# A change to a kernel

A Trainium2 kernel in Tile. Each change is traced through the code before it is run; then its result is given, and at the end why.

## The inputs

From the reference program:

~~~python
D_MODEL = 1024
BATCH = 1
SEQ = 512
DEPTH = 1
EPS = 1e-6
D_FF = 2816
FFN_RES_WEIGHT = 0.5
CONV_DIM = D_MODEL
CONV_K = 3
GLA_HEADS = 4
GLA_DK = D_MODEL // 2 // GLA_HEADS
GLA_DV = D_MODEL // GLA_HEADS
GLA_QK = GLA_HEADS * GLA_DK
GLA_V = GLA_HEADS * GLA_DV
GATE_RANK = 16
GATE_TAU = 16.0
CHUNK = 64
IN_SIZES = (CONV_DIM, CONV_DIM, CONV_DIM, GLA_QK, GLA_QK, GLA_V, GATE_RANK, GLA_V, D_MODEL, D_MODEL)
IN_COLS = sum(IN_SIZES)
SPLIT_POINTS = tuple(int(s) for s in np.cumsum(IN_SIZES)[:-1])
kernel_name = 'hybrid_conv_gla_macaron_block'
_drawn_inputs = setup_inputs
def setup_inputs(seed: int = 0) -> dict:
    key = jax.random.key(seed)
    ks = jax.random.split(key, 20)
    f32 = jnp.float32
    def nrm(k, shape, fan_in):
        return jax.random.normal(k, shape, f32) * (fan_in ** -0.5)
    def gain(k, shape):
        return 1.0 + 0.02 * jax.random.normal(k, shape, f32)
    L = DEPTH
    return {
        'x': jax.random.normal(ks[0], (BATCH, SEQ, D_MODEL), f32),
        'norm_ffn1_g': gain(ks[1], (L, D_MODEL)),
        'ffn1_w_gu': nrm(ks[2], (L, D_MODEL, 2 * D_FF), D_MODEL),
        'ffn1_w_down': nrm(ks[3], (L, D_FF, D_MODEL), D_FF),
        'norm_mix_g': gain(ks[4], (L, D_MODEL)),
        'w_in': nrm(ks[5], (L, D_MODEL, IN_COLS), D_MODEL),
        'conv_w': nrm(ks[6], (L, CONV_K, CONV_DIM), CONV_K),
        'gate_w_up': nrm(ks[7], (L, GATE_RANK, GLA_QK), GATE_RANK),
        'gate_b': 0.1 * jax.random.normal(ks[8], (L, GLA_QK), f32),
        'gla_norm_g': gain(ks[9], (L, GLA_V)),
        'w_out_conv': nrm(ks[10], (L, CONV_DIM, D_MODEL), CONV_DIM),
        'w_out_gla': nrm(ks[11], (L, GLA_V, D_MODEL), GLA_V),
        'w_o': nrm(ks[12], (L, D_MODEL, D_MODEL), D_MODEL),
        'norm_ffn2_g': gain(ks[13], (L, D_MODEL)),
        'ffn2_w_gu': nrm(ks[14], (L, D_MODEL, 2 * D_FF), D_MODEL),
        'ffn2_w_down': nrm(ks[15], (L, D_FF, D_MODEL), D_FF),
        'final_norm_g': gain(ks[16], (D_MODEL,)),
    }
def setup_inputs(seed=0):
    import zlib
    import numpy as np
    out = dict(_drawn_inputs(seed))
    spreads = {}
    factors = {'norm_ffn1_g': 4.843,
     'norm_mix_g': 2.903,
     'gate_b': 4.974,
     'gla_norm_g': 101.154,
     'norm_ffn2_g': 36.029,
     'final_norm_g': 23.427}
    for name, (base, spread) in spreads.items():
        noise = np.random.default_rng([zlib.crc32(name.encode()), seed]).standard_normal(out[name].shape)
        drawn = base * np.exp(spread * noise) if base else spread * noise
        out[name] = __import__('jax').numpy.asarray(drawn.astype(out[name].dtype))
    for name, factor in factors.items():
        out[name] = (out[name] * factor).astype(out[name].dtype)
    return out
~~~

## The kernel

This version passes the check below.

~~~python
from contextlib import ExitStack
import concourse.bass as bass
import concourse.tile as tile
from concourse import mybir
from concourse.masks import make_identity
from concourse._compat import with_exitstack
F32 = mybir.dt.float32
F32R = mybir.dt.float32r
I32 = mybir.dt.int32
AF = mybir.ActivationFunctionType
ALU = mybir.AluOpType
P = 128
S = 512
D = 1024
KD = D // P
DFF = 2816
KF = DFF // P
HEADS = 4
DK = 128
DV = 256
RANK = 16
CH = 64
NCH = S // CH
NTB = S // P
EPS = 1e-6
TAU = 16.0
CB, CC, CU, QO, KO, VO = 0, 1024, 2048, 3072, 3584, 4096
GL, RO, GA, GB = 5120, 5136, 6160, 7184
V_G1, V_GM, V_G2, V_GLA, V_CONV, V_GB = 0, 8, 16, 24, 32, 56
NVEC = 60
WARM = 12
def k_parts(kt):
    return [(k0, min(8, kt - k0)) for k0 in range(0, kt, 8)]
def single(mat, kt, col):
    return [(mat, k0, nk, (col,), P) for k0, nk in k_parts(kt)]
def group(mat, kt, cols):
    return [(mat, k0, 2, tuple(cols), P) for k0 in range(0, kt, 2)]
def wide(mat, kt, col):
    return [(mat, k0, 2, (col,), 512) for k0 in range(0, kt, 2)]
def full(mat, kt):
    return [(mat, k, 1, (0,), 1024) for k in range(kt)]
def weight_plan():
    plan = []
    def ffn(up, down, last=False):
        plan.extend(group(up, KD, (0, DFF, P, DFF + P)))
        for f in range(2, KF):
            plan.extend(single(up, KD, f * P))
            plan.extend(single(up, KD, DFF + f * P))
        if last:
            plan.extend(full(down, KF))
            return
        plan.extend(group(down, KF, (0, P, 2 * P, 3 * P)))
        for d in range(4, KD):
            plan.extend(single(down, KF, d * P))
    ffn("ffn1_w_gu", "ffn1_w_down")
    plan.extend(group("w_in", KD, (QO, KO, QO + P, KO + P)))
    plan.extend(wide("w_in", KD, VO))
    for h in (2, 3):
        plan.extend(single("w_in", KD, QO + h * P))
        plan.extend(single("w_in", KD, KO + h * P))
    plan.extend(wide("w_in", KD, VO + 512))
    for j in range(KD):
        for c in (CC, CU, CB):
            plan.extend(single("w_in", KD, c + j * P))
    for j in range(KD):
        plan.extend(single("w_in", KD, RO + j * P))
    for d in range(KD):
        plan.extend(single("w_in", KD, GA + d * P))
        plan.extend(single("w_out_conv", KD, d * P))
    for d in range(KD):
        plan.extend(single("w_in", KD, GB + d * P))
        plan.extend(single("w_out_gla", KD, d * P))
    plan.extend(group("w_o", KD, (0, P, 2 * P, 3 * P)))
    for d in range(4, KD):
        plan.extend(single("w_o", KD, d * P))
    ffn("ffn2_w_gu", "ffn2_w_down", last=True)
    return plan
PLAN = weight_plan()
def unit_cols(u):
    return u[2] * len(u[3]) * u[4]
class Weights:
    def __init__(self, nc, pools, wdram, ahead):
        self.nc = nc
        self.raw, self.hi, self.lo = pools
        self.w = wdram
        self.ahead = ahead
        self.issued = 0
        self.taken = 0
        self.off = 0
        self.ready = []
    def issue(self):
        nc = self.nc
        u = PLAN[self.issued]
        n = unit_cols(u)
        raw = self.raw.tile([P, 1024], F32, tag="raw", name=f"raw{self.issued}")
        nc.sync.dma_start(
            raw[:, :n], self.w[self.off : self.off + P * n].rearrange("(p n) -> p n", p=P)
        )
        h = self.hi.tile([P, 1024], F32R, tag="wh", name=f"wh{self.issued}")
        l = self.lo.tile([P, 1024], F32R, tag="wl", name=f"wl{self.issued}")
        nc.scalar.copy(h[:, :n], raw[:, :n])
        nc.vector.tensor_tensor(
            out=l[:, :n], in0=raw[:, :n], in1=h[:, :n].bitcast(F32), op=ALU.subtract
        )
        self.off += P * n
        self.issued += 1
        self.ready.append((h, l))
    def take(self, unit):
        assert PLAN[self.taken] == unit, (PLAN[self.taken], unit)
        while self.issued < len(PLAN) and self.issued <= self.taken + self.ahead:
            self.issue()
        self.taken += 1
        return self.ready.pop(0)
@with_exitstack
def block_kernel(ctx: ExitStack, tc: tile.TileContext, xT, vecs, gf, gup, wgl, wts, out):
    nc = tc.nc
    cpool = ctx.enter_context(tc.tile_pool(name="cpool", bufs=1))
    wraw = ctx.enter_context(tc.tile_pool(name="wraw", bufs=4))
    whi = ctx.enter_context(tc.tile_pool(name="whi", bufs=3))
    wlo = ctx.enter_context(tc.tile_pool(name="wlo", bufs=3))
    tp = ctx.enter_context(tc.tile_pool(name="tp", bufs=58))
    ps = ctx.enter_context(tc.tile_pool(name="ps", bufs=6, space=bass.MemoryType.PSUM))
    pa = ctx.enter_context(tc.tile_pool(name="pa", bufs=2, space=bass.MemoryType.PSUM))
    cnt = [0]
    def T(dtype=F32):
        cnt[0] += 1
        return tp.tile([P, S], dtype, tag="t", name=f"t{cnt[0]}")
    def MM():
        cnt[0] += 1
        return ps.tile([P, S], F32, tag="mm", name=f"mm{cnt[0]}")
    def AUX():
        cnt[0] += 1
        return pa.tile([P, S], F32, tag="aux", name=f"aux{cnt[0]}")
    W = Weights(nc, (wraw, whi, wlo), wts, 2)
    ones = cpool.tile([P, P], F32, tag="ones", name="ones")
    nc.gpsimd.memset(ones, 1.0)
    warm = AUX()
    for i in range(WARM):
        nc.tensor.matmul(warm[:, :P], ones, ones, start=True, stop=True)
    vec = cpool.tile([P, NVEC], F32, tag="vec", name="vec")
    nc.sync.dma_start(vec, vecs)
    x = [T() for k in range(KD)]
    for k in range(KD):
        nc.sync.dma_start(x[k], xT[k])
        if k % 2 == 0:
            W.issue()
    xh = [cpool.tile([P, S], F32R, tag=f"xh{k}", name=f"xh{k}") for k in range(KD)]
    xl = [cpool.tile([P, S], F32R, tag=f"xl{k}", name=f"xl{k}") for k in range(KD)]
    ident = cpool.tile([P, P], F32, tag="ident", name="ident")
    make_identity(nc, ident)
    ones_r = cpool.tile([P, P], F32R, tag="ones_r", name="ones_r")
    nc.gpsimd.tensor_copy(ones_r, ones)
    maskf = cpool.tile([P, P], F32, tag="maskf", name="maskf")
    mask = cpool.tile([P, P], I32, tag="mask", name="mask")
    nc.gpsimd.memset(maskf, 1.0)
    nc.gpsimd.affine_select(
        out=maskf, in_=maskf, pattern=[[1, P]], compare_op=ALU.is_ge, fill=0.0,
        base=0, channel_multiplier=-1,
    )
    nc.gpsimd.tensor_copy(mask, maskf)
    upad = []
    for i in range(2):
        u = cpool.tile([P, S + 2], F32, tag=f"upad{i}", name=f"upad{i}")
        nc.gpsimd.memset(u[:, :2], 0.0)
        upad.append(u)
    gl_raw = cpool.tile([P, KD, RANK], F32, tag="glraw", name="gl_raw")
    nc.sync.dma_start(gl_raw, wgl)
    gl_w = cpool.tile([P, KD, 3, 2 * RANK], F32R, tag="glw", name="gl_w")
    def mm3(o, wh, wl, ah, al, first, last):
        nc.tensor.matmul(o, wh, ah, start=first, stop=False)
        nc.tensor.matmul(o, wh, al, start=False, stop=False)
        nc.tensor.matmul(o, wl, ah, start=False, stop=last)
    def mm_single(mat, kt, col, ah, al):
        o = MM()
        for u in single(mat, kt, col):
            h, l = W.take(u)
            for i in range(u[2]):
                k = u[1] + i
                mm3(o, h[:, i * P : (i + 1) * P], l[:, i * P : (i + 1) * P],
                    ah[k], al[k], k == 0, k == kt - 1)
        return o
    def mm_group(mat, kt, cols, ah, al, extra=None):
        o = [MM() for _ in cols]
        n = len(cols)
        for u in group(mat, kt, cols):
            h, l = W.take(u)
            for i in range(u[2]):
                k = u[1] + i
                for c in range(n):
                    s = (i * n + c) * P
                    mm3(o[c], h[:, s : s + P], l[:, s : s + P], ah[k], al[k],
                        k == 0, k == kt - 1)
                if extra is not None:
                    extra(k)
        return o
    def mm_wide(mat, kt, col, ah, al):
        o = [MM() for _ in range(NTB)]
        for u in wide(mat, kt, col):
            h, l = W.take(u)
            for i in range(u[2]):
                k = u[1] + i
                wh = h[:, i * 512 : (i + 1) * 512]
                wl = l[:, i * 512 : (i + 1) * 512]
                for t in range(NTB):
                    a = ah[k][:, t * P : (t + 1) * P]
                    b = al[k][:, t * P : (t + 1) * P]
                    nc.tensor.matmul(o[t], a, wh, start=k == 0, stop=False)
                    nc.tensor.matmul(o[t], a, wl, start=False, stop=False)
                    nc.tensor.matmul(o[t], b, wh, start=False, stop=k == kt - 1)
        return o
    def split(v):
        h = T(F32R)
        l = T(F32R)
        nc.scalar.copy(h, v)
        nc.vector.tensor_tensor(out=l, in0=v, in1=h.bitcast(F32), op=ALU.subtract)
        return h, l
    class Norm:
        def __init__(self, goff):
            self.goff = goff
            self.acc = cpool.tile([P, S], F32, tag="acc", name=f"acc{goff}")
        def add(self, k):
            g = vec[:, self.goff + k : self.goff + k + 1]
            nc.scalar.activation(xh[k], x[k], AF.Copy, scale=g)
            nc.vector.scalar_tensor_tensor(
                out=xl[k], in0=x[k], scalar=g, in1=xh[k].bitcast(F32),
                op0=ALU.mult, op1=ALU.subtract,
            )
            if k == 0:
                nc.scalar.activation(self.acc, x[k], AF.Square)
            else:
                sq = T()
                nc.scalar.activation(sq, x[k], AF.Square)
                nc.gpsimd.tensor_tensor(out=self.acc, in0=self.acc, in1=sq, op=ALU.add)
        def finish(self):
            return rstd_rows([self.acc], D)[0]
    def rstd_rows(accs, width):
        n = len(accs)
        cnt[0] += 1
        i = cnt[0]
        def small(tag):
            t = cpool.tile([P, HEADS * 16], F32, tag=tag, name=f"{tag}{i}")
            return t[:, : 16 * n]
        v, s, r, q = small("st_v"), small("st_s"), small("st_r"), small("st_q")
        for a, acc in enumerate(accs):
            h, l = split(acc)
            st = AUX()
            nc.tensor.matmul(st, ones_r, h, start=True, stop=False)
            nc.tensor.matmul(st, ones_r, l, start=False, stop=True)
            t = T()
            nc.vector.transpose(t, st)
            nc.vector.tensor_scalar(
                out=v[:, 16 * a : 16 * (a + 1)],
                in0=t.rearrange("p (b c) -> p b c", c=32)[:, :, 0],
                scalar1=1.0 / width, scalar2=EPS, op0=ALU.mult, op1=ALU.add)
        newton_rsqrt(r, v, s, q)
        rows = []
        for a in range(n):
            t = T()
            nc.vector.tensor_copy(
                t.rearrange("p (b c) -> p b c", c=32),
                r[:, 16 * a : 16 * (a + 1)].unsqueeze(2).to_broadcast([P, 16, 32]))
            row = cpool.tile([P, S], F32, tag="row", name=f"row{i}") if n == 1 else T()
            nc.vector.transpose(row, t)
            rows.append(row)
        return rows
    def newton_rsqrt(r, v, s, q):
        nc.scalar.activation(s, v, AF.Sqrt)
        nc.vector.reciprocal(s, s)
        nc.vector.tensor_tensor(out=q, in0=s, in1=s, op=ALU.mult)
        nc.vector.tensor_tensor(out=q, in0=q, in1=v, op=ALU.mult)
        nc.vector.tensor_scalar(out=q, in0=q, scalar1=-0.5, scalar2=1.5,
                                op0=ALU.mult, op1=ALU.add)
        nc.vector.tensor_tensor(out=r, in0=s, in1=q, op=ALU.mult)
    def mul(out_, a, b, eng=None):
        (eng or nc.vector).tensor_tensor(out=out_, in0=a, in1=b, op=ALU.mult)
    def ffn(up, down, norm, nxt):
        hid_h, hid_l = [], []
        def pair(gp, up_):
            s = T()
            mul(s, gp, row)
            nc.scalar.activation(s, s, AF.Silu)
            mul(s, up_, s)
            h, l = split(s)
            hid_h.append(h)
            hid_l.append(l)
        o = mm_group(up, KD, (0, DFF, P, DFF + P), xh, xl)
        row = norm.finish()
        half = cpool.tile([P, S], F32, tag="hrow", name=f"hrow{norm.goff}")
        nc.scalar.activation(half, row, AF.Copy, scale=0.5)
        pair(o[0], o[1])
        pair(o[2], o[3])
        for f in range(2, KF):
            gp = mm_single(up, KD, f * P, xh, xl)
            up_ = mm_single(up, KD, DFF + f * P, xh, xl)
            pair(gp, up_)
            if nxt is None and f in to_natural:
                natural(*to_natural[f])
        if nxt is None:
            return last_down(down, hid_h, hid_l, half)
        def evac(d, o):
            t = T()
            mul(t, o, half)
            nc.vector.tensor_tensor(out=x[d], in0=x[d], in1=t, op=ALU.add)
            nxt.add(d)
        for d, o in enumerate(mm_group(down, KF, (0, P, 2 * P, 3 * P), hid_h, hid_l)):
            evac(d, o)
        for d in range(4, KD):
            evac(d, mm_single(down, KF, d * P, hid_h, hid_l))
    xn = [[None, None] for _ in range(NTB)]
    to_natural = {2 + 2 * i: (i // 2, i % 2) for i in range(2 * NTB)}
    def natural(t, e):
        o = AUX()
        for i in range(4):
            nc.tensor.transpose(o[:, i * P : (i + 1) * P], x[4 * e + i][:, t * P : (t + 1) * P],
                                ident)
        xn[t][e] = T()
        nc.scalar.copy(xn[t][e], o)
    def last_down(down, ah, al, half):
        hp = AUX()
        for t in range(NTB):
            nc.tensor.transpose(hp[:, t * P : (t + 1) * P], half[:, t * P : (t + 1) * P], ident)
        hcol = cpool.tile([P, NTB], F32, tag="hcol", name="hcol")
        nc.vector.tensor_copy(hcol, hp.rearrange("p (t i) -> p t i", i=P)[:, :, 0])
        gr = []
        for e in range(2):
            g = T()
            nc.sync.dma_start(g, gf[:, 512 * e : 512 * (e + 1)].to_broadcast([P, 512]))
            gr.append(g)
        o = [[MM(), MM()] for t in range(NTB - 1)] + [[AUX(), AUX()]]
        def mm(t, e, k, w):
            wh, wl = (a[:, 512 * e : 512 * (e + 1)] for a in w)
            a = ah[k][:, t * P : (t + 1) * P]
            b = al[k][:, t * P : (t + 1) * P]
            nc.tensor.matmul(o[t][e], a, wh, start=k == 0, stop=False)
            nc.tensor.matmul(o[t][e], a, wl, start=False, stop=False)
            nc.tensor.matmul(o[t][e], b, wh, start=False, stop=k == KF - 1)
        units = full(down, KF)
        for k in range(KF - 2):
            w = W.take(units[k])
            for t in range(NTB):
                for e in range(2):
                    mm(t, e, k, w)
        w = [W.take(u) for u in units[KF - 2 :]]
        for t in range(NTB):
            cnt[0] += 1
            sm = cpool.tile([P, 8], F32, tag="fin", name=f"fin{t}", bufs=2)
            for e in range(2):
                for i in range(2):
                    mm(t, e, KF - 2 + i, w[i])
                xt = xn[t][e]
                nc.vector.scalar_tensor_tensor(out=xt, in0=o[t][e], scalar=hcol[:, t : t + 1],
                                               in1=xt, op0=ALU.mult, op1=ALU.add)
                sq = T()
                nc.scalar.activation(sq, xt, AF.Square, accum_out=sm[:, e : e + 1])
                mul(xt, xt, gr[e])
            v = sm[:, 2:3]
            nc.vector.tensor_tensor(out=v, in0=sm[:, 0:1], in1=sm[:, 1:2], op=ALU.add)
            nc.vector.tensor_scalar(out=v, in0=v, scalar1=1.0 / D, scalar2=EPS,
                                    op0=ALU.mult, op1=ALU.add)
            r = sm[:, 3:4]
            newton_rsqrt(r, v, sm[:, 4:5], sm[:, 5:6])
            nc.scalar.activation(xn[t][0], xn[t][0], AF.Copy, scale=r)
            nc.sync.dma_start(out[t, 0], xn[t][0])
            nc.vector.tensor_scalar(out=xn[t][1], in0=xn[t][1], scalar1=r, scalar2=None,
                                    op0=ALU.mult)
            nc.sync.dma_start(out[t, 1], xn[t][1])
    def mixer(norm, nxt):
        reset = T()
        nc.gpsimd.memset(reset, 1.0)
        nc.gpsimd.memset(reset.rearrange("p (c t) -> p c t", t=CH)[:, :, 0:1], 0.0)
        sc = []
        for i in range(2):
            s = T()
            nc.gpsimd.memset(s, 0.0)
            sc.append(s)
        nc.vector.tensor_copy(gl_w[:, :, 0, :RANK], gl_raw)
        nc.vector.tensor_tensor(out=gl_w[:, :, 0, RANK:], in0=gl_raw,
                                in1=gl_w[:, :, 0, :RANK].bitcast(F32), op=ALU.subtract)
        for i in (1, 2):
            nc.gpsimd.tensor_copy(gl_w[:, :, i], gl_w[:, :, 0].bitcast(F32))
        R2, R3 = 2 * RANK, 6 * RANK
        gup_f = T()
        for i in range(6):
            nc.sync.dma_start(gup_f[i * RANK : (i + 1) * RANK], gup)
        gup_w = T(F32R)
        nc.scalar.copy(gup_w[:R3], gup_f[:R3])
        nc.vector.tensor_tensor(out=gup_w[R2 : 2 * R2], in0=gup_f[R2 : 2 * R2],
                                in1=gup_w[R2 : 2 * R2].bitcast(F32), op=ALU.subtract)
        gps = AUX()
        def gate_k(k):
            w = gl_w[:, k].rearrange("p a b -> p (a b)")
            nc.tensor.matmul(gps[:R3], w, xh[k], start=k == 0, stop=False)
            nc.tensor.matmul(gps[:R3], w, xl[k], start=False, stop=k == KD - 1)
        qk = mm_group("w_in", KD, (QO, KO, QO + P, KO + P), xh, xl, extra=gate_k)
        row = norm.finish()
        row2 = T()
        mul(row2, row, row, nc.gpsimd)
        glr_f, glr = T(), T(F32R)
        mul(glr_f[:R3], gps[:R3], row[:R3])
        nc.scalar.copy(glr[:R3], glr_f[:R3])
        nc.vector.tensor_tensor(out=glr[2 * R2 : R3], in0=glr_f[2 * R2 : R3],
                                in1=glr[2 * R2 : R3].bitcast(F32), op=ALU.subtract)
        def evac_q(o):
            t = T()
            nc.vector.scalar_tensor_tensor(out=t, in0=o, scalar=DK ** -0.5, in1=row,
                                           op0=ALU.mult, op1=ALU.mult)
            return t
        def evac_k(o):
            t = T()
            mul(t, o, row2)
            return t
        q = [evac_q(qk[0]), evac_q(qk[2])]
        k = [evac_k(qk[1]), evac_k(qk[3])]
        def chunks(t):
            return t.rearrange("p (c t) -> p c t", t=CH)
        def gates(h):
            a = AUX()
            nc.tensor.matmul(a, gup_w[:R3, h * DK : (h + 1) * DK], glr[:R3],
                             start=True, stop=True)
            b = vec[:, V_GB + h : V_GB + h + 1]
            e = T()
            nc.scalar.activation(e, a, AF.Abs, bias=b)
            nc.scalar.activation(e, e, AF.Exp, scale=-1.0)
            nc.scalar.activation(e, e, AF.Ln, bias=1.0)
            m = T()
            nc.vector.tensor_scalar(out=m, in0=a, scalar1=b, scalar2=0.0,
                                    op0=ALU.add, op1=ALU.min)
            nc.vector.tensor_tensor(out=m, in0=m, in1=e, op=ALU.subtract)
            c = T()
            nc.vector.tensor_tensor_scan(out=c, data0=reset, data1=m, initial=0.0,
                                         op0=ALU.mult, op1=ALU.add)
            return c
        def decays(h, c):
            c3 = chunks(c)
            d1 = T()
            nc.vector.tensor_tensor(out=chunks(d1), in0=c3,
                                    in1=c3[:, :, CH // 2 - 1 : CH // 2].to_broadcast([P, NCH, CH]),
                                    op=ALU.subtract)
            d2 = T()
            nc.vector.tensor_tensor(out=chunks(d2),
                                    in0=c3[:, :, CH - 1 : CH].to_broadcast([P, NCH, CH]),
                                    in1=c3, op=ALU.subtract)
            cnt[0] += 1
            sm = cpool.tile([P, 2, NCH], F32, tag="sm", name=f"sm{cnt[0]}", bufs=HEADS)
            nc.scalar.activation(sm[:, 0], c3[:, :, CH // 2 - 1], AF.Exp, scale=1.0 / TAU)
            nc.scalar.activation(sm[:, 1], c3[:, :, CH - 1], AF.Exp, scale=1.0 / TAU)
            e1 = T()
            nc.scalar.activation(e1, d1, AF.Exp, scale=1.0 / TAU)
            nc.scalar.activation(d1, d1, AF.Exp, scale=-1.0 / TAU)
            nc.scalar.activation(d2, d2, AF.Exp, scale=1.0 / TAU)
            return e1, d1, d2, sm
        def pairs(t):
            return t.rearrange("p (b e t) -> p b e t", e=2, t=CH)
        def qk_scale(q_, k_, dec):
            e1, e2, e3, sm = dec
            mul(e1, e1, q_)
            mul(e2, e2, k_)
            gp = nc.gpsimd
            sm4 = sm.rearrange("p a (b e) -> p a b e", e=2)
            def bc(t):
                return t.unsqueeze(2).to_broadcast([P, NTB, CH])
            ref, dc = sm4[:, 0], sm4[:, 1]
            x_ = T()
            x4 = x_.rearrange("p (a b t) -> p a b t", a=2, t=CH)
            qx, kx = x4[:, 0], x4[:, 1]
            qs = T()
            mul(kx, pairs(e3)[:, :, 0], pairs(k_)[:, :, 0], gp)
            mul(pairs(e3)[:, :, 1], pairs(e3)[:, :, 1], pairs(k_)[:, :, 1], gp)
            mul(pairs(e3)[:, :, 0], kx, bc(dc[:, :, 1]), gp)
            mul(qx, pairs(e1)[:, :, 1], bc(ref[:, :, 1]), gp)
            mul(pairs(qs)[:, :, 1], qx, bc(dc[:, :, 0]), gp)
            mul(pairs(qs)[:, :, 0], pairs(e1)[:, :, 0], bc(ref[:, :, 0]), gp)
            cnt[0] += 1
            d2 = cpool.tile([P, NTB], F32, tag="d2", name=f"d2_{cnt[0]}", bufs=HEADS)
            mul(d2, dc[:, :, 0], dc[:, :, 1], gp)
            return e1, e2, e3, qx, kx, qs, d2
        decs = [decays(h, gates(h)) for h in range(HEADS)]
        gla_in = [qk_scale(q[h], k[h], decs[h]) for h in range(2)]
        vt = [[None] * NTB for _ in range(2)]
        def v_half(i):
            for t, o in enumerate(mm_wide("w_in", KD, VO + 512 * i, xh, xl)):
                vt[i][t] = T()
                nc.scalar.copy(vt[i][t], o)
        o_sb = [None] * KD
        o_sq = [None] * HEADS
        def gla_state(h):
            qr, kr, ks, qx, kx, qs, d2 = gla_in[h]
            st = AUX()
            for t in range(NTB):
                b = slice(t * P, (t + 1) * P)
                nc.tensor.matmul(st[:, b], kr[:, b], qr[:, b], start=True, stop=True)
                nc.tensor.matmul(st[:CH, t * P + CH : (t + 1) * P], kx[:, t], qx[:, t],
                                 start=True, stop=True)
            s = sc[h % 2]
            nc.vector.copy_predicated(
                s.rearrange("p (b i) -> p b i", i=P),
                mask.unsqueeze(1).to_broadcast([P, NTB, P]),
                st.rearrange("p (b i) -> p b i", i=P),
            )
            n = NTB - 1
            tr = AUX()
            for t in range(n):
                b = slice(t * P, (t + 1) * P)
                nc.tensor.transpose(tr[:, b], ks[:, b], ident)
            kst = T()
            nc.scalar.copy(kst[:, : n * P], tr[:, : n * P])
            states = []
            prev = None
            for t in range(n):
                if t % 2 == 0:
                    kv = AUX()
                    stt = T()
                hc = slice((t % 2) * DV, (t % 2) * DV + DV)
                nc.tensor.matmul(kv[:, hc], kst[:, t * P : (t + 1) * P],
                                 vt[h // 2][t][:, (h % 2) * DV : (h % 2) * DV + DV],
                                 start=True, stop=True)
                if prev is None:
                    nc.vector.tensor_copy(stt[:, hc], kv[:, hc])
                else:
                    nc.vector.scalar_tensor_tensor(out=stt[:, hc], in0=prev,
                                                   scalar=d2[:, t : t + 1], in1=kv[:, hc],
                                                   op0=ALU.mult, op1=ALU.add)
                prev = stt[:, hc]
                states.append(prev)
            return s, states
        def gla_out(h, s, states):
            qs = gla_in[h][5]
            for e in range(2):
                o = AUX()
                vc = (h % 2) * DV + e * P
                for t in range(NTB):
                    b = slice(t * P, (t + 1) * P)
                    nc.tensor.matmul(o[:, b], vt[h // 2][t][:, vc : vc + P], s[:, b],
                                     start=True, stop=t == 0)
                    if t > 0:
                        nc.tensor.matmul(o[:, b], states[t - 1][:, e * P : (e + 1) * P],
                                         qs[:, b], start=False, stop=True)
                ot = T()
                nc.vector.tensor_copy(ot, o)
                o_sb[2 * h + e] = ot
                sq = T()
                nc.scalar.activation(sq, o, AF.Square)
                if e == 0:
                    o_sq[h] = sq
                else:
                    nc.gpsimd.tensor_tensor(out=o_sq[h], in0=o_sq[h], in1=sq, op=ALU.add)
        c_h, c_l = [], []
        def conv(j):
            cc = mm_single("w_in", KD, CC + j * P, xh, xl)
            t = T()
            mul(t, cc, row2)
            cu = mm_single("w_in", KD, CU + j * P, xh, xl)
            u = upad[j % 2]
            mul(u[:, 2:], cu, t)
            def cw(i):
                return vec[:, V_CONV + i * KD + j : V_CONV + i * KD + j + 1]
            nc.scalar.activation(t, u[:, 0:S], AF.Copy, scale=cw(0))
            for i in (1, 2):
                nc.vector.scalar_tensor_tensor(out=t, in0=u[:, i : i + S], scalar=cw(i), in1=t,
                                               op0=ALU.mult, op1=ALU.add)
            mul(t, t, row, nc.gpsimd)
            cb = mm_single("w_in", KD, CB + j * P, xh, xl)
            mul(t, cb, t)
            h, l = split(t)
            c_h.append(h)
            c_l.append(l)
        v_half(0)
        for h in (2, 3):
            qp = mm_single("w_in", KD, QO + h * P, xh, xl)
            kp = mm_single("w_in", KD, KO + h * P, xh, xl)
            gla_in.append(qk_scale(evac_q(qp), evac_k(kp), decs[h]))
        v_half(1)
        for h in range(HEADS):
            st = gla_state(h)
            conv(2 * h)
            gla_out(h, *st)
            conv(2 * h + 1)
        og_h, og_l = [None] * KD, [None] * KD
        rp = mm_single("w_in", KD, RO, xh, xl)
        orow = rstd_rows(o_sq, DV)
        for j in range(KD):
            if j > 0:
                rp = mm_single("w_in", KD, RO + j * P, xh, xl)
            sr = T()
            mul(sr, rp, row)
            nc.scalar.activation(sr, sr, AF.Silu)
            t = o_sb[j]
            nc.vector.scalar_tensor_tensor(out=t, in0=t, scalar=vec[:, V_GLA + j : V_GLA + j + 1],
                                           in1=orow[j // 2], op0=ALU.mult, op1=ALU.mult)
            mul(t, t, sr, nc.gpsimd)
            og_h[j], og_l[j] = split(t)
        m = []
        for d in range(KD):
            gp = mm_single("w_in", KD, GA + d * P, xh, xl)
            t = T()
            mul(t, gp, row)
            nc.scalar.activation(t, t, AF.Sigmoid)
            yp = mm_single("w_out_conv", KD, d * P, c_h, c_l)
            mul(t, yp, t)
            m.append(t)
        m_h, m_l = [], []
        for d in range(KD):
            gp = mm_single("w_in", KD, GB + d * P, xh, xl)
            t = T()
            mul(t, gp, row)
            nc.scalar.activation(t, t, AF.Sigmoid)
            yp = mm_single("w_out_gla", KD, d * P, og_h, og_l)
            mul(t, yp, t)
            nc.vector.tensor_tensor(out=m[d], in0=m[d], in1=t, op=ALU.add)
            h, l = split(m[d])
            m_h.append(h)
            m_l.append(l)
        def evac(d, o):
            nc.vector.tensor_tensor(out=x[d], in0=o, in1=x[d], op=ALU.add)
            nxt.add(d)
        for d, o in enumerate(mm_group("w_o", KD, (0, P, 2 * P, 3 * P), m_h, m_l)):
            evac(d, o)
        for d in range(4, KD):
            evac(d, mm_single("w_o", KD, d * P, m_h, m_l))
    n1 = Norm(V_G1)
    for k in range(KD):
        n1.add(k)
    nm = Norm(V_GM)
    ffn("ffn1_w_gu", "ffn1_w_down", n1, nm)
    n2 = Norm(V_G2)
    mixer(nm, n2)
    ffn("ffn2_w_gu", "ffn2_w_down", n2, None)
def kernel(**inputs):
    import numpy as _np
    import concourse.bacc as _bacc
    import concourse.tile as _tile
    from concourse import mybir as _mybir
    from concourse.bass_utils import run_bass_kernel_spmd as _run
    def cols(a):
        a = _np.asarray(a).reshape(-1, P)
        return a.T
    def block(u):
        mat, k0, nk, cs, w = u
        a = mats[mat]
        b = _np.stack([a[k0 * P : (k0 + nk) * P, c : c + w].reshape(nk, P, w) for c in cs], axis=1)
        return b.transpose(2, 0, 1, 3).reshape(-1)
    i = {n: _np.asarray(a) for n, a in inputs.items()}
    mats = {n: i[n][0] for n in ("ffn1_w_gu", "ffn1_w_down", "w_in", "w_out_conv", "w_out_gla",
                                 "w_o", "ffn2_w_gu", "ffn2_w_down")}
    arrays = {
        "xT": _np.ascontiguousarray(i["x"][0].T.reshape(KD, P, S)),
        "vecs": _np.ascontiguousarray(_np.concatenate(
            [cols(i[n]) for n in ("norm_ffn1_g", "norm_mix_g", "norm_ffn2_g",
                                  "gla_norm_g", "conv_w", "gate_b")], axis=1)),
        "gf": _np.ascontiguousarray(i["final_norm_g"].reshape(1, D)),
        "gup": _np.ascontiguousarray(i["gate_w_up"][0]),
        "wgl": _np.ascontiguousarray(
            mats["w_in"][:, GL : GL + RANK].reshape(KD, P, RANK).transpose(1, 0, 2)),
        "wts": _np.concatenate([block(u) for u in PLAN]),
    }
    nc = _bacc.Bacc("TRN2", target_bir_lowering=False, num_devices=1)
    args = [nc.dram_tensor(n, a.shape, _mybir.dt.from_np(a.dtype), kind="ExternalInput").ap()
            for n, a in arrays.items()]
    args.append(nc.dram_tensor("y", (NTB, 2, P, 512), _mybir.dt.float32, kind="ExternalOutput").ap())
    with _tile.TileContext(nc) as tc:
        block_kernel(tc, *args)
    r = _run(nc, [arrays], core_ids=[0])
    y = r.results[0]["y"]
    return _np.ascontiguousarray(y.transpose(0, 2, 1, 3)).reshape(1, S, D)
~~~

## The check

Each version is built for the chip and then run in the instruction-level simulator with its race detector on. The run must end, and the outputs must be finite and agree with the reference within bounds. A version can fail by a data race, a semaphore race, a deadlock, NaN or inf, wrong values, a read of memory that it has not written, or a refusal by the build. The simulator fills memory that was never written with NaN and refuses most reads of bytes that still belong to an earlier tile. Tile gives a tile its slot at its first write; tiles of one tag take their slots in the order in which the code first writes them, while other ready work may be reordered; a deadlock over slots is found when the kernel is built.

## Change 1, to the kernel above

~~~diff
--- before.py
+++ after.py
@@ -9,6 +9,7 @@
 I32 = mybir.dt.int32
 AF = mybir.ActivationFunctionType
 ALU = mybir.AluOpType
+ENG = mybir.EngineType
 P = 128
 S = 512
 D = 1024
@@ -28,13 +29,15 @@
 GL, RO, GA, GB = 5120, 5136, 6160, 7184
 V_G1, V_GM, V_G2, V_GLA, V_CONV, V_GB = 0, 8, 16, 24, 32, 56
 NVEC = 60
-WARM = 12
+WARM = 10
 def k_parts(kt):
     return [(k0, min(8, kt - k0)) for k0 in range(0, kt, 8)]
 def single(mat, kt, col):
     return [(mat, k0, nk, (col,), P) for k0, nk in k_parts(kt)]
-def group(mat, kt, cols):
-    return [(mat, k0, 2, tuple(cols), P) for k0 in range(0, kt, 2)]
+def group(mat, kt, cols, slow=False):
+    parts = [(0, 1), (1, 1)] if slow else [(0, 2)]
+    parts += [(k0, 2) for k0 in range(2, kt, 2)]
+    return [(mat, k0, nk, tuple(cols), P) for k0, nk in parts]
 def wide(mat, kt, col):
     return [(mat, k0, 2, (col,), 512) for k0 in range(0, kt, 2)]
 def full(mat, kt):
@@ -42,7 +45,7 @@
 def weight_plan():
     plan = []
     def ffn(up, down, last=False):
-        plan.extend(group(up, KD, (0, DFF, P, DFF + P)))
+        plan.extend(group(up, KD, (0, DFF, P, DFF + P), slow=not last))
         for f in range(2, KF):
             plan.extend(single(up, KD, f * P))
             plan.extend(single(up, KD, DFF + f * P))
@@ -54,10 +57,10 @@
             plan.extend(single(down, KF, d * P))
     ffn("ffn1_w_gu", "ffn1_w_down")
     plan.extend(group("w_in", KD, (QO, KO, QO + P, KO + P)))
-    plan.extend(wide("w_in", KD, VO))
     for h in (2, 3):
         plan.extend(single("w_in", KD, QO + h * P))
         plan.extend(single("w_in", KD, KO + h * P))
+    plan.extend(wide("w_in", KD, VO))
     plan.extend(wide("w_in", KD, VO + 512))
     for j in range(KD):
         for c in (CC, CU, CB):
@@ -137,12 +140,14 @@
     warm = AUX()
     for i in range(WARM):
         nc.tensor.matmul(warm[:, :P], ones, ones, start=True, stop=True)
+    warm_act = cpool.tile([P, 1], F32, tag="warm_act", name="warm_act")
+    nc.scalar.activation(warm_act, ones[:, 0:1], AF.Silu)
     vec = cpool.tile([P, NVEC], F32, tag="vec", name="vec")
-    nc.sync.dma_start(vec, vecs)
+    nc.scalar.dma_start(vec, vecs)
     x = [T() for k in range(KD)]
     for k in range(KD):
         nc.sync.dma_start(x[k], xT[k])
-        if k % 2 == 0:
+        if k < 2 or k % 2 == 0 and k < 6:
             W.issue()
     xh = [cpool.tile([P, S], F32R, tag=f"xh{k}", name=f"xh{k}") for k in range(KD)]
     xl = [cpool.tile([P, S], F32R, tag=f"xl{k}", name=f"xl{k}") for k in range(KD)]
@@ -179,17 +184,18 @@
                 mm3(o, h[:, i * P : (i + 1) * P], l[:, i * P : (i + 1) * P],
                     ah[k], al[k], k == 0, k == kt - 1)
         return o
-    def mm_group(mat, kt, cols, ah, al, extra=None):
+    def mm_group(mat, kt, cols, ah, al, extra=None, slow=False):
         o = [MM() for _ in cols]
         n = len(cols)
-        for u in group(mat, kt, cols):
+        for u in group(mat, kt, cols, slow):
             h, l = W.take(u)
             for i in range(u[2]):
                 k = u[1] + i
-                for c in range(n):
-                    s = (i * n + c) * P
-                    mm3(o[c], h[:, s : s + P], l[:, s : s + P], ah[k], al[k],
-                        k == 0, k == kt - 1)
+                for j, (w, a) in enumerate(((h, ah), (h, al), (l, ah))):
+                    for c in range(n):
+                        s = (i * n + c) * P
+                        nc.tensor.matmul(o[c], w[:, s : s + P], a[k], start=k == 0 and j == 0,
+                                         stop=k == kt - 1 and j == 2)
                 if extra is not None:
                     extra(k)
         return o
@@ -218,9 +224,13 @@
         def __init__(self, goff):
             self.goff = goff
             self.acc = cpool.tile([P, S], F32, tag="acc", name=f"acc{goff}")
-        def add(self, k):
+        def add(self, k, sooner=False):
             g = vec[:, self.goff + k : self.goff + k + 1]
-            nc.scalar.activation(xh[k], x[k], AF.Copy, scale=g)
+            if sooner and k == 0:
+                nc.vector.tensor_scalar(out=xh[k], in0=x[k], scalar1=g, scalar2=None,
+                                        op0=ALU.mult)
+            else:
+                nc.scalar.activation(xh[k], x[k], AF.Copy, scale=g)
             nc.vector.scalar_tensor_tensor(
                 out=xl[k], in0=x[k], scalar=g, in1=xh[k].bitcast(F32),
                 op0=ALU.mult, op1=ALU.subtract,
@@ -283,7 +293,7 @@
             h, l = split(s)
             hid_h.append(h)
             hid_l.append(l)
-        o = mm_group(up, KD, (0, DFF, P, DFF + P), xh, xl)
+        o = mm_group(up, KD, (0, DFF, P, DFF + P), xh, xl, slow=nxt is not None)
         row = norm.finish()
         half = cpool.tile([P, S], F32, tag="hrow", name=f"hrow{norm.goff}")
         nc.scalar.activation(half, row, AF.Copy, scale=0.5)
@@ -341,29 +351,62 @@
                 for e in range(2):
                     mm(t, e, k, w)
         w = [W.take(u) for u in units[KF - 2 :]]
-        for t in range(NTB):
-            cnt[0] += 1
-            sm = cpool.tile([P, 8], F32, tag="fin", name=f"fin{t}", bufs=2)
-            for e in range(2):
-                for i in range(2):
-                    mm(t, e, KF - 2 + i, w[i])
-                xt = xn[t][e]
-                nc.vector.scalar_tensor_tensor(out=xt, in0=o[t][e], scalar=hcol[:, t : t + 1],
-                                               in1=xt, op0=ALU.mult, op1=ALU.add)
-                sq = T()
-                nc.scalar.activation(sq, xt, AF.Square, accum_out=sm[:, e : e + 1])
-                mul(xt, xt, gr[e])
-            v = sm[:, 2:3]
-            nc.vector.tensor_tensor(out=v, in0=sm[:, 0:1], in1=sm[:, 1:2], op=ALU.add)
-            nc.vector.tensor_scalar(out=v, in0=v, scalar1=1.0 / D, scalar2=EPS,
+        fin = []
+        last = NTB - 1
+        def part(t, e):
+            s0, s1, b0, v, r, q = fin[t]
+            for i in range(2):
+                mm(t, e, KF - 2 + i, w[i])
+            xt = xn[t][e]
+            nc.vector.scalar_tensor_tensor(out=xt, in0=o[t][e], scalar=hcol[:, t : t + 1],
+                                           in1=xt, op0=ALU.mult, op1=ALU.add)
+            nc.scalar.activation(xh[2 * t + e], xt, AF.Square, accum_out=s1 if e else s0)
+            if e == 0 or t == last:
+                xn[t][e] = T()
+                mul(xn[t][e], xt, gr[e], nc.vector if e else nc.gpsimd)
+            if e == 0:
+                nc.scalar.activation(b0, s0, AF.Copy, scale=1.0 / D, bias=EPS)
+            else:
+                nc.scalar.activation(r, s1, AF.Sqrt, scale=1.0 / D, bias=b0)
+        def rstd(t):
+            s0, s1, b0, v, r, q = fin[t]
+            nc.vector.scalar_tensor_tensor(out=v, in0=s1, scalar=1.0 / D, in1=b0,
+                                           op0=ALU.mult, op1=ALU.add)
+            nc.vector.reciprocal(r, r)
+            nc.vector.scalar_tensor_tensor(out=q, in0=r, scalar=r, in1=v,
+                                           op0=ALU.mult, op1=ALU.mult)
+            nc.vector.tensor_scalar(out=q, in0=q, scalar1=-0.5, scalar2=1.5,
                                     op0=ALU.mult, op1=ALU.add)
-            r = sm[:, 3:4]
-            newton_rsqrt(r, v, sm[:, 4:5], sm[:, 5:6])
+            if t != last:
+                mul(r, r, q)
+        def store(t):
+            s0, s1, b0, v, r, q = fin[t]
+            if t == last:
+                for e in (1, 0):
+                    xt = xn[t][e]
+                    nc.vector.tensor_scalar(out=xt, in0=xt, scalar1=r, scalar2=q,
+                                            op0=ALU.mult, op1=ALU.mult)
+                    nc.sync.dma_start(out[t, e], xt)
+                return
             nc.scalar.activation(xn[t][0], xn[t][0], AF.Copy, scale=r)
             nc.sync.dma_start(out[t, 0], xn[t][0])
-            nc.vector.tensor_scalar(out=xn[t][1], in0=xn[t][1], scalar1=r, scalar2=None,
-                                    op0=ALU.mult)
+            nc.gpsimd.scalar_tensor_tensor(out=xn[t][1], in0=xn[t][1], scalar=r, in1=gr[1],
+                                           op0=ALU.mult, op1=ALU.mult)
             nc.sync.dma_start(out[t, 1], xn[t][1])
+        with tc.manual_schedule(engines={ENG.PE, ENG.DVE, ENG.Activation, ENG.Pool}):
+            early = cpool.tile([P, 1], F32, tag="early", name="early")
+            nc.scalar.activation(early, ah[KF - 1][:, 0:1].bitcast(F32), AF.Square)
+            nc.scalar.activation(early, early, AF.Sqrt)
+            for t in range(NTB):
+                sm = cpool.tile([P, 8], F32, tag="fin", name=f"fin{t}", bufs=2)
+                fin.append([sm[:, i : i + 1] for i in range(6)])
+                part(t, 0)
+                if t > 0:
+                    rstd(t - 1)
+                    store(t - 1)
+                part(t, 1)
+            rstd(last)
+            store(last)
     def mixer(norm, nxt):
         reset = T()
         nc.gpsimd.memset(reset, 1.0)
@@ -413,23 +456,31 @@
         k = [evac_k(qk[1]), evac_k(qk[3])]
         def chunks(t):
             return t.rearrange("p (c t) -> p c t", t=CH)
-        def gates(h):
-            a = AUX()
-            nc.tensor.matmul(a, gup_w[:R3, h * DK : (h + 1) * DK], glr[:R3],
-                             start=True, stop=True)
-            b = vec[:, V_GB + h : V_GB + h + 1]
-            e = T()
-            nc.scalar.activation(e, a, AF.Abs, bias=b)
-            nc.scalar.activation(e, e, AF.Exp, scale=-1.0)
-            nc.scalar.activation(e, e, AF.Ln, bias=1.0)
-            m = T()
-            nc.vector.tensor_scalar(out=m, in0=a, scalar1=b, scalar2=0.0,
-                                    op0=ALU.add, op1=ALU.min)
-            nc.vector.tensor_tensor(out=m, in0=m, in1=e, op=ALU.subtract)
-            c = T()
-            nc.vector.tensor_tensor_scan(out=c, data0=reset, data1=m, initial=0.0,
-                                         op0=ALU.mult, op1=ALU.add)
-            return c
+        def gates():
+            es, ms = [], []
+            for h in range(HEADS):
+                a = AUX()
+                nc.tensor.matmul(a, gup_w[:R3, h * DK : (h + 1) * DK], glr[:R3],
+                                 start=True, stop=True)
+                b = vec[:, V_GB + h : V_GB + h + 1]
+                e, m = T(), T()
+                nc.scalar.activation(e, a, AF.Abs, bias=b)
+                nc.vector.tensor_scalar(out=m, in0=a, scalar1=b, scalar2=0.0,
+                                        op0=ALU.add, op1=ALU.min)
+                es.append(e)
+                ms.append(m)
+            for e in es:
+                nc.scalar.activation(e, e, AF.Exp, scale=-1.0)
+            for e in es:
+                nc.scalar.activation(e, e, AF.Ln, bias=1.0)
+            cs = []
+            for e, m in zip(es, ms):
+                nc.vector.tensor_tensor(out=m, in0=m, in1=e, op=ALU.subtract)
+                c = T()
+                nc.vector.tensor_tensor_scan(out=c, data0=reset, data1=m, initial=0.0,
+                                             op0=ALU.mult, op1=ALU.add)
+                cs.append(c)
+            return cs
         def decays(h, c):
             c3 = chunks(c)
             d1 = T()
@@ -474,8 +525,6 @@
             d2 = cpool.tile([P, NTB], F32, tag="d2", name=f"d2_{cnt[0]}", bufs=HEADS)
             mul(d2, dc[:, :, 0], dc[:, :, 1], gp)
             return e1, e2, e3, qx, kx, qs, d2
-        decs = [decays(h, gates(h)) for h in range(HEADS)]
-        gla_in = [qk_scale(q[h], k[h], decs[h]) for h in range(2)]
         vt = [[None] * NTB for _ in range(2)]
         def v_half(i):
             for t, o in enumerate(mm_wide("w_in", KD, VO + 512 * i, xh, xl)):
@@ -564,12 +613,15 @@
             h, l = split(t)
             c_h.append(h)
             c_l.append(l)
+        for h in (2, 3):
+            q.append(evac_q(mm_single("w_in", KD, QO + h * P, xh, xl)))
+            k.append(evac_k(mm_single("w_in", KD, KO + h * P, xh, xl)))
+        with tc.manual_schedule(engines={ENG.Activation}):
+            cums = gates()
         v_half(0)
-        for h in (2, 3):
-            qp = mm_single("w_in", KD, QO + h * P, xh, xl)
-            kp = mm_single("w_in", KD, KO + h * P, xh, xl)
-            gla_in.append(qk_scale(evac_q(qp), evac_k(kp), decs[h]))
+        decs = [decays(h, cums[h]) for h in range(HEADS)]
         v_half(1)
+        gla_in = [qk_scale(q[h], k[h], decs[h]) for h in range(HEADS)]
         for h in range(HEADS):
             st = gla_state(h)
             conv(2 * h)
@@ -619,7 +671,7 @@
             evac(d, mm_single("w_o", KD, d * P, m_h, m_l))
     n1 = Norm(V_G1)
     for k in range(KD):
-        n1.add(k)
+        n1.add(k, sooner=True)
     nm = Norm(V_GM)
     ffn("ffn1_w_gu", "ffn1_w_down", n1, nm)
     n2 = Norm(V_G2)
~~~

### Trace

1. Hunks in order.
- `ENG` is a new alias, and `WARM` goes from 12 to 10.
- `group(..., slow)` splits the first unit in two. The plan uses it for the first FFN up group, and the two q/k single pairs move ahead of the first wide unit.
- A `warm_act` tile [P,1] is added. The `vec` load moves to the scalar queue. Early weight issues happen at k = 0, 1, 2, 4.
- `mm_group` reorders its matmuls term by term over four PSUM tiles.
- `Norm.add` writes `xh[0]` from VectorE when `sooner` is set.
- The tail becomes `part`/`rstd`/`store` under `manual_schedule`. It uses tag `fin` (2 bufs), `early`, new T tiles, and `xh[...]` as a dump.
- `gates` handles four heads at once. `decays` and `qk_scale` move.

2. Plan against takes.
- With kt=8 and slow, `parts` is (0,1),(1,1),(2,2),(4,2),(6,2), which covers k 0..7. Without slow it is (0,2),(2,2),(4,2),(6,2). For kt=22 it is 11 pairs as before.
- The plan's `slow=not last` is true for the first FFN. The code's `slow=nxt is not None` is true there too, since nxt is nm. Both are false for the second FFN, and the down groups use the default in both places.
- In the mixer, the plan has group, then Q2 K2 Q3 K3, wide VO, wide VO+512, conv. The code runs `mm_group`, the loop `for h in (2, 3)` with q then k, `v_half(0)`, `v_half(1)`, then `conv`. The assertion in `take` holds.

3. Layout of the one-k unit. `unit_cols` gives 1*4*128 = 512. The host block stacks to (1,4,128,128) and transposes to partition, k, column, w. The device reads `s = (i * n + c) * P` with i=0, so 0, 128, 256, 384. Offsets advance by `P * n` on both sides.

4. Could four early issues against 3 `wh` slots lock up? The issues are units 0..3, also four in the old code. wh3 needs wh0 released, which happens after the matmuls of unit 0. Those need `xh[0]`, `xl[0]` and wh0/wl0. `xh[0]` now comes from VectorE and `xl[0]` follows it. None of these need wh3, and this region is not manually ordered, so ready ScalarE work may go ahead. `take(0)` and `take(1)` issue nothing (4 > 2, 4 > 3), and `take(2)` issues unit 4. From there unit k+2 needs unit k-1, whose matmuls are already written in the code. No cycle.

5. Accumulation in `mm_group`. For each o[c] the first matmul is k=0, j=0 with start, and the last is k=kt-1, j=2 with stop. Each o[c] is [P,512] fp32, which is one whole bank. The Trainium skill's PSUM page says `first_mm` clears the bits of the bank it writes, so interleaving four groups in four banks disturbs none. The gate group in AUX is another bank. Each sum keeps its terms hi·hi, hi·lo, lo·hi.

6. Small new writes. `warm_act` reads `ones[:, 0:1]`, written by the memset. `tensor_scalar` on `xh[0]` has an F32 [P,1] scalar from `vec`, which its DMA writes. `xl[0]` subtracts the rounded value that was really stored, so the split stays exact to the same order.

7. Mixer, AUX slots under the ScalarE manual block. gates(h) allocates four `a` over 2 slots. `gps` is read by `mul(glr_f[:R3], gps[:R3], ...)`, written earlier. a2 needs a0's Abs (ScalarE) and tensor_scalar (VectorE). In ScalarE's order Abs0 precedes Abs2, and tensor_scalar0 reads only a0 and `vec`. Exp comes after all Abs, Ln after all Exp. VectorE's subtraction waits on Ln. All of this goes forward in program order, and weight copies ahead of the block depend only on matmuls written before it.

8. T slots (58) in the mixer. x 8, reset 1, sc 2 and row2 1 give 12; q and k for four heads give 20. During gates: glr and gup_w 2, e and m 8, c 4, so 34. After: 24. `v_half(0)` brings 28, decays add 12 for 40 before the c tiles go (36), and `v_half(1)` gives 40. `qk_scale` adds 8, so at most 48, and returns the 8 q/k tiles, leaving 40. The head loop then starts with the same live set as before. Tags `sm` and `d2` have 4 bufs for four heads.

9. Names. `q` and `k` are lists before the append. `gla_in` is bound before `gla_state` is called. `row`, `row2` and `reset` stay alive: the `row` tag is next used by the following norm, after every mixer reader in code order.

10. Tail, `fin` tag with 2 slots. sm0 is first written in part(0,0), sm1 in part(1,0). At t=1, rstd(0) and store(0) follow, so the last reads of sm0 are in the code before part(2,0) writes sm2. sm3 at part(3,0) needs sm1, last read by store(1) during t=2. The fixed order on each engine contains the release first. A deadlock would need the store after the next-but-one part, which is not so.

11. Tail engine orders. PE: mm(0,0), mm(0,1), mm(1,0), mm(1,1)... VectorE: stt00, stt01, stt10, rstd0, stt11... ScalarE: Sq00, b0, Sq01, Sqrt, Sq10, b0, copy of store(0), Sq11. rstd(0) needs Sqrt(0), earlier on ScalarE; store(0) needs rstd(0), earlier on VectorE. Last trip: rstd(3) leaves `r` unmultiplied, and store applies r and q in one tensor_scalar, both F32 and so of the same dtype, as the skill's VectorE page requires of two pointer scalars.

12. T slots in the tail. hid 44, xn 8, gr 2 = 54, and each `xn[t][e] = T()` adds one while the old tile is released after Square and mul. Five replacements occur in all. hid tiles for k<20 free up as well. Even at one to four in flight, 58 suffices.

13. Arithmetic. b0 = s0/D + EPS; r = sqrt(s1/D + b0); v is the same sum; reciprocal; q = r*r*v; 1.5 - 0.5q. This is the old Newton step. Is the gain applied once? e=0: `mul` with gr[0] in part, then scale only. e=1, t<3: no mul in part, gr[1] in store. e=1, t=3: mul in part, scale in store. Each exactly once.

14. Dump into `xh[2 * t + e]`: indices 0..7, last read by the up matmuls of the second FFN, which Tile orders. It is never read afterwards. `early` reads `hid_h[21]`, written.

15. Legality. GpSimd operands in the tail are xn, r and gr, all SBUF; o[t][e] is read only by VectorE, one PSUM input. `nc.gpsimd.scalar_tensor_tensor` is a form new to this kernel, and the Trainium skill does not say whether GpSimd carries it; nothing printed refuses it. Copy with immediate bias EPS fits func(scale*in+bias).

16. Weighing. No fault was found. The riskiest access is sm's slot reuse inside the fixed order, closed by `store(t - 1)` standing before the next trip's `part(t, 0)`. The residue is a build refusal of the GpSimd form or of the manual block. A pass is the forecast.

Verdict before the run: it passes the check (chance of passing: 85 in 100).

### Result

The version was refused by the build.

~~~text
ValueError: I-8347: Engine Pool is invalid for TensorScalarPtr instruction. Must be DVE. A scalar_tensor_tensor runs only on the Vector engine (DVE), and the compiler refuses the program. Use nc.vector.scalar_tensor_tensor
  line 679, in block_kernel: ffn("ffn2_w_gu", "ffn2_w_down", n2, None)
  line 309, in ffn: return last_down(down, hid_h, hid_l, half)
  line 406, in last_down: store(t - 1)
  line 393, in store: nc.gpsimd.scalar_tensor_tensor(out=xn[t][1], in0=xn[t][1], scalar=r, in1=gr[1],
~~~

## Trying a fix

The error for instruction I-8347 says that engine Pool is invalid for TensorScalarPtr, which is what a `scalar_tensor_tensor` becomes, and that only DVE runs it. The frames give line 406, `store(t - 1)`, and line 393, `nc.gpsimd.scalar_tensor_tensor(out=xn[t][1], ...)`. The first such call is made at t=1, for store(0), so the build stops there. The old tail scaled `xn[t][1]` by `r` on VectorE after an earlier `mul` by `gr[1]`; change 1 joined both products and moved them to GpSimd. The repair has to supply (xn*r)*gr[1] in a form that its engine accepts. `nc.vector` takes the same operands unchanged and keeps the join; two GpSimd instructions would be a larger edit. Every other printed `scalar_tensor_tensor` is on `nc.vector`; the remaining GpSimd products are `tensor_tensor`, which the passing kernel already uses.

~~~diff
--- before.py
+++ after.py
@@ -391,5 +391,5 @@
             nc.scalar.activation(xn[t][0], xn[t][0], AF.Copy, scale=r)
             nc.sync.dma_start(out[t, 0], xn[t][0])
-            nc.gpsimd.scalar_tensor_tensor(out=xn[t][1], in0=xn[t][1], scalar=r, in1=gr[1],
+            nc.vector.scalar_tensor_tensor(out=xn[t][1], in0=xn[t][1], scalar=r, in1=gr[1],
                                            op0=ALU.mult, op1=ALU.mult)
             nc.sync.dma_start(out[t, 1], xn[t][1])
~~~

VectorE runs this form in `part` and `rstd` already, and the operands all lie in SBUF. In the fixed order it stands after `mul(r, r, q)` of the same trip and before the product of `part(t, 1)`, so it waits only on earlier work and closes no cycle over the two `fin` slots. The product is unchanged. The remaining risk is a fault hidden by the early refusal, such as a race or a deadlock in a manual block; a pass is more likely. Chance of passing: 86 in 100.

The patched version passed the check.

The run confirms that the GpSimd call was what the build refused, and that the rest of change 1 passes together; no hunk was tested alone, and the patched version was not run on a chip. The patch cures the fault, for the check. It gives up the move of this product to GpSimd: VectorE now runs it before the `part(t, 1)` product. Two GpSimd `mul` calls, by a broadcast `r` and by `gr[1]`, would be another mend, untested.

## Why change 1 failed

An instruction has to be one that its engine accepts, wherever its operands lie. The rule comes from the build's message. That `xn`, `r` and `gr[1]` are all in SBUF settles the access of GpSimd to the data, and not whether GpSimd carries the fused form.

Before the change these lines were protected by the engine: beside the matmuls and transposes, the tail used VectorE and ScalarE alone for its arithmetic, and GpSimd had memsets, copies, `affine_select` and `tensor_tensor` elsewhere in the kernel.

On a chip. The build refuses this version, so no program exists and nothing reaches a chip.

The trace in hindsight. Step 15 went wrong. It reached the right line, called it "a form new to this kernel", and then let it stand with "nothing printed refuses it". That treats the absence of a rule as permission for the pair of engine and instruction. Step 16 kept the GpSimd form as residue only, and gave as the riskiest access the reuse of the `fin` slots, which does hold.

The printed code gave a warning. Every `scalar_tensor_tensor` of the kernel before the change, in `Norm.add`, `evac_q`, `conv`, `gla_state`, the `V_GLA` loop of `mixer` and `last_down`, is on `nc.vector`, while GpSimd products go through `tensor_tensor`. The pattern does not prove the rule, but a pair without precedent deserved a much lower chance than 85.

The recounts in steps 4, 8 and 12 hold where the case needs them: four early issues before and after the change, at most 48 T tiles after `gates` (a bound, since some are released sooner), and five replacements in the tail. The manual blocks and the `fin` tag with 2 slots remain in the patched version, which passed.

To carry over. When a change puts an instruction on another engine, or joins two into a fused form there, check that the engine accepts that instruction, and not only that it can reach the operands; the build's message here allows `scalar_tensor_tensor` on the Vector engine alone.
